# A change to a kernel

A Trainium2 kernel in raw Bass. Each change is traced through the code before it is run; then its result is given, and at the end why.

## The inputs

From the reference program:

~~~python
D_MODEL = 1024
BATCH = 1
SEQ = 512
DEPTH = 2
GRID_W = 64
CTX_LEN = 256
N_MIXERS = 2
N_ATTN_LAYERS = (DEPTH + N_MIXERS - 1) // N_MIXERS
N_RET_LAYERS = DEPTH // N_MIXERS
HEAD_DIM = 64
N_HEADS = D_MODEL // HEAD_DIM
N_KV_HEADS = N_HEADS // 4
GQA_GROUP = N_HEADS // N_KV_HEADS
WINDOW = 128
ATTN_BLOCK = 128
ATTN_PROJ = (N_HEADS + 2 * N_KV_HEADS) * HEAD_DIM
RET_HEADS = D_MODEL // 256
RET_QK_DIM = D_MODEL // RET_HEADS
RET_V_DIM = 2 * D_MODEL // RET_HEADS
RET_VWIDTH = 2 * D_MODEL
RET_CHUNK = 128
RET_PROJ = 2 * D_MODEL + 2 * RET_VWIDTH
D_FF = -(-8 * D_MODEL // (3 * 256)) * 256
ROPE_BASE = 10000.0
EPS = 1e-6
NEG_INF = -1e30
HY_WIDTH = D_MODEL // 4
HY_GROUPS = 4
ATT_WIDTH = D_MODEL // 2
ATT_HEADS = 4
ATT_HEAD_DIM = ATT_WIDTH // (2 * ATT_HEADS)
POOL_WINDOWS = (2, 4, 8, 16)
POOL_WIDTH = D_MODEL - HY_WIDTH - ATT_WIDTH
POOL_GROUP = POOL_WIDTH // len(POOL_WINDOWS)
IN_WIDTH = 3 * HY_WIDTH + 3 * ATT_WIDTH + POOL_WIDTH
ROPE_THETA = 500000.0
def setup_inputs(seed=0):
    out = dict(first_inputs(seed))
    for name, value in second_inputs(seed + 1).items():
        if name != "x":
            out[name + "_2"] = value
    return out
def setup_inputs(seed=0):
    import zlib
    import numpy as np
    out = dict(_drawn_inputs(seed))
    spreads = {}
    factors = {'norm1_g': 4.291,
     'norm2_g': 4.164,
     'attn_q_norm': 8.0,
     'attn_k_norm': 8.0,
     'attn_sink': 8.0,
     'ret_gn_g': 6.874,
     'hy_conv_b_2': 3.981,
     'hy_fb1_2': 5.807,
     'hy_freq1_2': 5.002,
     'hy_fb2_2': 4.341,
     'hy_freq2_2': 5.056,
     'att_lq1_2': 8.0,
     'att_lk1_2': 4.78,
     'att_lk2_2': 9.41,
     'att_subln_g_2': 3.531,
     'pool_b_2': 7.455,
     'pool_scale_2': 3.926,
     'moe_bgc_2': 5.582,
     'moe_bgf_2': 28.236,
     'ple_bg_2': 27.55,
     'att_lq2_2': 3.278}
    for name, (base, spread) in spreads.items():
        noise = np.random.default_rng([zlib.crc32(name.encode()), seed]).standard_normal(out[name].shape)
        drawn = base * np.exp(spread * noise) if base else spread * noise
        out[name] = jnp.asarray(drawn.astype(out[name].dtype))
    for name, factor in factors.items():
        out[name] = (out[name] * factor).astype(out[name].dtype)
    return out
~~~

## The kernel

This version passes the check below. Parts that the changes do not touch are left out, as marked.

~~~python
import itertools
import math
from contextlib import ExitStack
import numpy as np
import concourse.bass as bass
from concourse import mybir
from concourse.alu_op_type import AluOpType as ALU
F32 = mybir.dt.float32
F32R = mybir.dt.float32r
ACT = mybir.ActivationFunctionType
AX = mybir.AxisListType
P = 128
D = 1024
S = 512
# ... lines 15 to 21 left out
NUNIT = (2 * S + 16 * (ROWS - 1)) // ROWS
NQ = -(-NUNIT // 4)
# ... lines 24 to 31 left out
NB = 13056
NR = 18432
# ... lines 34 to 63 left out
class Nothing:
    def then_inc(self, sem, by):
        return self
NOTHING = Nothing()
class Engine:
    def __init__(self, e):
        self.e, self.met, self.at = e, {}, ()
    def wait_ge(self, sem, value):
        if self.met.get(sem.name, 0) < value:
            self.met[sem.name] = value
            if self.e is not None:
                self.e.wait_ge(sem, value)
    def matmul(self, o, w, x, first, last):
        return NOTHING if self.e is None else self.e.matmul(o, w, x, start=first, stop=last)
    def transpose(self, o, x, ident):
        return NOTHING if self.e is None else self.e.transpose(o, x, ident)
    def transpose_first(self, o, x, ident, first):
        return NOTHING if self.e is None else self.e.matmul(o, x, ident, start=first, stop=False, is_transpose=True)
    def activation(self, *a, **k):
        return NOTHING if self.e is None else self.e.activation(*a, **k)
    def tensor_copy(self, *a):
        return NOTHING if self.e is None else self.e.tensor_copy(*a)
    def tensor_tensor(self, *a):
        return NOTHING if self.e is None else self.e.tensor_tensor(*a)
# ... lines 88 to 98 left out
        return NOTHING if self.e is None else self.e.reduce_max(o, x, AX.X, negate=True)
    def reduce_sum(self, o, x):
        return NOTHING if self.e is None else self.e.reduce_sum(o, x, AX.X)
# ... lines 102 to 105 left out
    def dma_start(self, o, i):
        return NOTHING if self.e is None else self.e.dma_start(o, i)
    def dma_if(self, used, o, i):
        return NOTHING if self.e is None else self.e.dma_start(o, i, cond=used)
# ... lines 110 to 121 left out
        return 0 if self.e is None else self.e.value_load(x, min_val=low, max_val=high)
class Signal:
# ... lines 124 to 127 left out
    def done(self, *events, by=1):
        self.n += by
        for event in events:
            self.table[event] = self.n
        return self.sem, by
    def mark(self, event):
        self.table[event] = self.n
    def at(self, event):
        return self.sem, self.value(event)
    def value(self, event):
        return self.table[event] if self.sure else self.table.get(event, 0)
    def now(self):
        return self.sem, self.n
class Ring:
    def __init__(self, aps):
        self.aps, self.n, self.place, self.back, self.before = aps, 0, {}, {}, ()
    def restart(self):
        self.n = 0
    def take(self, name):
        self.place[name] = self.n
        self.n += 1
        return self.of(name)
    def of(self, name):
        return self.aps[self.place.get(name, 0) % len(self.aps)]
# ... lines 152 to 154 left out
    def give(self, name, *counts):
        self.back[self.place.get(name, -1)] = counts
    def behind(self, name, q):
        return self.back.get(self.place[name] + 1 + q - len(self.aps), ())
def build(nc, io, out):
    ctx = ExitStack()
    with ctx:
# ... lines 162 to 164 left out
        def signal(name):
            signals.append(Signal(ctx.enter_context(nc.semaphore(name))))
            return signals[-1]
# ... lines 168 to 170 left out
        XF = sb("XF", [P, NX])
# ... lines 172 to 174 left out
        RTX = nc.alloc_sbuf_tensor_at("RTX", [P, NR], F32, offset=rt_at)
        RTF = RT[:, :].bitcast(F32)
        bf_at = nc.sbuf_base
        BF = sb("BF", [P, NB])
# ... lines 179 to 187 left out
        IDT = sb("IDT", [P, P])
        MEAN = {n: sb(f"MEAN{n}", [P, P]) for n in (128, 512, 1024)}
        BD64 = sb("BD64", [P, P])
        SM = sb("SM", [P, 1100])
# ... lines 192 to 197 left out
        VLX = nc.alloc_sbuf_tensor_at("VLX", [P, 3072], F32, offset=vl_at)
# ... lines 199 to 202 left out
        XS = [XF[:, 0:4096].rearrange("p (k t) -> p k t", k=8), XF[:, 4096:6144].rearrange("p (k t) -> p k t", k=8)]
# ... lines 204 to 212 left out
        HS = [Pair(0, 8, S), Pair(8192, 8, L)]
        XP = [(0, 0, S), (1, S, L)]
# ... lines 215 to 220 stand in the diff
        ada_in = [signal(f"l_a{z}") for z in range(12)]
        unit_in = [[signal(f"l_q{n}{z}") for z in range(2)] for n in range(NQ)]
        in_free, out_free, first_in = signal("s_in"), signal("s_out"), signal("l_first")
        bank = ring([PS[:, i, :] for i in range(8)])
# ... lines 225 to 230 left out
        def scr(i, n=512):
            return SCR[:, i, 0:n]
# ... lines 233 to 235 left out
        EPS6, EPS5, ONE = sm(1), sm(1), sm(1)
        class Weights:
            def __init__(self):
# ... lines 239 to 246 left out
                turn, held = [0, 0], {}
# ... lines 248 to 292 left out
        def load_unit(sp, u):
            name, i = UNITS[u]
            r, b = W.raw[u], W.raw_before[u]
            if b is not None:
                sp.wait_ge(*(pe_done.at(("unit", b)) if W.plain[b] else W.lo_done(b)))
            if (name, i) in (("win1", 0), ("win1", 1)):
                for g in range(6):
                    sp.wait_ge(*got_in[g].at(("g", 0, g // 2)))
            sp.dma_start(W.raw_aps[r], io[name][i]).then_inc(*W.raw_in[r].done(("raw", u), by=16))
        def hi_upto(act, event, last=len(UNITS)):
            while W.high < len(UNITS):
# ... lines 304 to 310 left out
                if W.part_before[u] is not None:
                    act.wait_ge(*pe_done.at(("unit", W.part_before[u])))
# ... lines 313 to 343 left out
        def act_constants(act, name, place, at, event):
            src = io[name]
            act.dma_start(BF[:, at:at + src.shape[1]], src).then_inc(*const_in[place].done(event, by=16))
        def take_bank(pe, name, n=512):
            o = bank.take(name)[:, 0:n]
            for count in bank.empty(name):
                pe.wait_ge(*count)
            return o
# ... lines 352 to 372 left out
        def pe_project_pair(pe, keys, parts, ready):
# ... lines 374 to 376 left out
            for i, k in itertools.product(range(len(parts)), range(8)):
                j = parts[i][0]
                for z, key in enumerate(keys):
                    if i == k == 0:
                        us.append((next_unit(pe), W.u))
                    unit, u = us[z]
# ... lines 383 to 425 left out
        def act_square(act, s, k, j, n, x, *counts):
# ... lines 427 to 429 left out
            act.activation(q, x, ACT.Square).then_inc(*act_done.done(("sq", s, k, j)))
# ... lines 431 to 473 left out
        def act_table(act, function):
            n = next(tables) % 64
            act.activation(TBL[:, n:n + 1], EPS6, function).then_inc(*act_done.done())
        def act_root(act, s, j, n, eps):
# ... lines 478 to 481 left out
            act.activation(r, bank.of(("mean", s, j))[:, 0:n], ACT.Sqrt, bias=eps).then_inc(*act_done.done(("rr", s, j)))
# ... lines 483 to 505 left out
        def act_norm(act, s, k, j, n, B):
            h = h_ring.of(("h", s, k, j))[:, 0:n]
            act.wait_ge(*dve_done.at(("h", s, k, j)))
            act.activation(HS[j].hi[:, k, :], h, ACT.Identity, bias=B[:, k:k + 1]).then_inc(*act_done.done(("hi", s, k, j)))
            if k % 2:
                act.wait_ge(*act_done.now())
                act.activation(h, h, ACT.Identity, bias=B[:, k:k + 1]).then_inc(*act_done.done(("hb", s, k, j)))
# ... lines 513 to 553 left out
        def dve_residual(dve, s, m, parts, gate, before):
            for j, _, n in parts:
# ... lines 556 to 559 left out
                dve.scalar_tensor_tensor(x, bank.of((s, "out", m, j))[:, 0:n], gate(j, m), x, ALU.mult, ALU.add).then_inc(
# ... lines 561 to 587 left out
        def sp_ada(sp, a, b):
            for m in range(a, b):
                if m >= 32:
                    sp.wait_ge(*pe_done.at(("ada", m - 8)))
                elif m >= 24:
                    sp.wait_ge(*pe_done.at(("part", 2, 2, 1)))
                elif m >= 21:
                    sp.wait_ge(*pe_done.at(("ada", m - 5 if m < 23 else 20)))
                elif m >= 12:
                    sp.wait_ge(*pe_done.at(("ada", m - 12)))
                sp.dma_start(ada_slot(m), io["ada0"][m]).then_inc(*ada_in[m % 12].done(("ada", m), by=16))
        def sp_ada1(sp, m):
            sp.wait_ge(*(dve_done.at(("ada1", m - 6)) if m >= 6 else dve_done.at("attention over")))
            sp.dma_start(RING1[m % 6], io["ada1"][m]).then_inc(*ada_in[m % 6].done(("ada1", m), by=16))
# ... lines 602 to 628 left out
        def act_start(act):
            act.dma_start(PRM[:, :], io["prm"]).then_inc(*prm_in.done(by=16))
# ... lines 631 to 773 left out
        def pe_head_pair(pe, keys):
# ... lines 775 to 777 left out
            for z, k in PAIR_ORDER:
                if k == 0:
                    units.append((next_unit(pe), W.u))
                unit, u = units[z]
# ... lines 782 to 1555 left out
        def act_ret(act):
            rms_act(act, "ret", XP, AB[1][0][1], "ff0")
            for h in range(4):
# ... lines 1559 to 1578 left out
                act.activation(CX, DIF[:, 256:896], ACT.Exp, scale=lf, bias=lgL[:, h:h + 1]).then_inc(*act_done.done())
                act.activation(CY, DIF[:, 256:896], ACT.Exp, scale=nlb[:, h:h + 1], bias=lgS[:, h:h + 1]).then_inc(
# ... lines 1581 to 1601 left out
                for e in range(4):
# ... lines 1603 to 1606 left out
                    act.activation(q, OS[e], ACT.Square).then_inc(*act_done.done(("rsq", h, e)))
                hi_upto(act, ("rg", h, 1, 0))
                act.wait_ge(*pe_done.at(("rvar", h)))
                act.activation(RR, bank.of(("rvar", h)), ACT.Sqrt, bias=EPS6).then_inc(*act_done.done(("rroot", h)))
# ... lines 1611 to 1726 left out
        def dve_decays(dve, dl, own):
# ... lines 1728 to 1754 left out
            dve.wait_ge(*const_in["c_a"].at("c_l1"))
        def pool_ret(pool):
# ... lines 1757 to 1767 left out
            for h in range(4):
# ... lines 1769 to 1774 left out
                for half in range(2):
                    for tl in range(6):
                        lo_upto(pool, ("rv", h, half, tl))
                        if (half, tl) == (0, 2):
                            pool.wait_ge(*act_done.at(("M1", h)))
                            pool.tensor_tensor(M1[:, 384:512], M1[:, 384:512], IDT[:, :], ALU.add).then_inc(*pool_done.done())
# ... lines 1781 to 1800 left out
        X = XS[0]
        def pe_layer_norm(pe, s):
# ... lines 1803 to 1806 left out
            pe.matmul(o, MEAN[1024][:, :], X[:, 7, :], False, True).then_inc(*pe_done.done(("mu", s)))
# ... lines 1808 to 1824 left out
        def dve_layer_norm(dve, s, g, b, before):
            dve.wait_ge(*pe_done.at(("mu", s)))
            dve.wait_ge(*dve_done.now())
            for k in range(8):
                dve.tensor_tensor(X[:, k, :], X[:, k, :], bank.of(("mu", s)), ALU.subtract).then_inc(*dve_done.done(("c", s, k)))
# ... lines 1830 to 1843 left out
        def h_stage(i):
            return "ln0" if i == 0 else ("ln2", 0)
        COS2, SIN2 = BF[:, 0:512], BF[:, 512:1024]
        ICN = BF[:, 1024:2048].rearrange("p (a t) -> p a t", a=2)
        ALT = BF[:, 2048:2049]
        pw, lq, wg = BF[:, 2056:2312], BF[:, 2312:2568], BF[:, 2568:2728]
        VK = BF[:, 2728:6824].rearrange("p (a b c) -> p a b c", a=4, b=2)
        q2 = BF[:, 6824:8872].rearrange("p (a t) -> p a t", a=4)
# ... lines 1852 to 1860 stand in the diff
        SPEC = [VLX[:, 0:2048].rearrange("p (n c) -> p n c", n=4), VK[:, :, 0, :]]
        PART = [VLX[:, 2048 + 512 * z:2560 + 512 * z].rearrange("p (z c) -> p z c", z=2) for z in range(2)]
        x0 = XF[:, 3096:4120].rearrange("p (a t) -> p a t", a=2)
        vT = XF[:, 4120:5144].rearrange("p (a t) -> p a t", a=2)
        Y2 = Pair(8192, 8, S)
        rn, la, subg = SM[:, 488:490], SM[:, 490:494], SM[:, 494:495]
# ... lines 1867 to 1874 stand in the diff
        PPART = XF[:, 5144:5656].rearrange("p (z c) -> p z c", z=2)
        HYO = [k2[:, 2, :], k2[:, 3, :]]
        AT2, ON, ORR = [scr(5), scr(7)], [scr(4), scr(6)], [scr(8), scr(8), scr(8), scr(1)]
        OM = [PS[:, b, :] for b in (1, 1, 5, 6)]
        AR = [RTX[:, a + 512 * q:a + 512 * q + 512] for a, n in ((16384, 4), (10240, 2), (14336, 2)) for q in range(n)]
# ... lines 1880 to 1887 left out
        def times(k):
            a = 256 * (k % 2) + k // 2
            return slice(a, a + 255, 2)
# ... lines 1891 to 1894 left out
        def unit_of(name, j):
            return UNITS.index((name, j))
        def turned_at(it):
            return [divmod(it - 6, 4)] if 6 <= it < 18 else []
        def valued_at(it):
            return [divmod(it - 7, 4)] if 7 <= it < 18 else []
# ... lines 1901 to 1916 stand in the diff
                pe_project(pe, ("qk", i, m), 8, XO, h_pair)
            for half in range(2):
# ... lines 1919 to 1921 left out
                pe_done.mark(("unit", W.u - 1))
                pe_done.mark(("unit", W.u))
            for c in range(2):
                for k in range(4):
                    o = take_bank(pe, ("vkT", i, c, k))
                    pe.wait_ge(*dve_done.at(("vT", i)))
# ... lines 1928 to 1933 stand in the diff
                pe_project(pe, ("qk", i, m), 8, XO, h_pair)
            pe_attention2(pe, i)
            pe_done.mark(("h used", h_stage(i)))
            pe_outputs(pe, ("wo", i), 8, XO, lambda k, j: Y2.pair(k), lambda k, j: [pool_done.at(("y", i, k))], OUT_ORDER)
        def pe_hidden(pe, i, z, x):
# ... lines 1939 to 1960 stand in the diff
            pe.wait_ge(*pool_done.at(("vk", i, 3)))
# ... lines 1962 to 1965 left out
        def pe_forward(pe, i, n):
# ... lines 1967 to 1976 left out
            t.then_inc(*pe_done.done(("ft", i, n), *([("unit", at)] if c == 3 else [])))
        def pe_back(pe, i, z):
# ... lines 1979 to 1987 left out
            t.then_inc(*pe_done.done(("back", i, z), *([("unit", at)] if c else [])))
# ... lines 1989 to 2074 left out
            act.activation(Y2.hi[:, k, :], x, ACT.Copy).then_inc(*act_done.done(("y", i, k)))
        def act_mix(act, i):
# ... lines 2077 to 2093 stand in the diff
                act_rot(act, i, m, bank.of(("qk", i, m, 0)))
                bank.give(("qk", i, m, 0), act_done.now())
            for half in range(2):
                for tl in range(4):
                    key = ("vt2", i, half, tl)
                    hi_upto(act, key, unit_of(f"wqa{i}", 1))
# ... lines 2100 to 2104 left out
            for c in range(2):
                for k in range(4):
# ... lines 2107 to 2109 left out
                    act.activation(VK[:, k, 1, c * P:c * P + P], o, ACT.Copy).then_inc(*act_done.done(("vk", i)))
# ... lines 2111 to 2161 left out
            act.dma_start(LTB, io["c_m"]).then_inc(*const_in["c_m"].done(("c_m", i), by=16))
            act.wait_ge(*pe_done.at(("aT", i, 3, 3)))
            for z in range(2):
                act.dma_start(PTS[z], io[f"pt{i}"][:, z, :]).then_inc(*const_in[f"pt{z}"].done(("pt", i), by=16))
            for m in range(8):
                hi_upto(act, ("wo", i, m, 0))
        def act_forward(act, i, n):
            act.wait_ge(*pe_done.at(("ft", i, max(n, 5) if n >= 4 else n)))
# ... lines 2170 to 2184 stand in the diff
            hi_upto(act, ("qk", i, m, 0), last)
            act.wait_ge(*pe_done.at(("qk", i, m, 0)))
# ... lines 2187 to 2195 left out
        def act_output(act, i, h):
# ... lines 2197 to 2205 left out
            act.activation(ORR[h], o, ACT.Square).then_inc(*act_done.done(("osq", i, h)))
        def act_mean(act, i, h):
            act.wait_ge(*pe_done.at(("om", i, h)))
# ... lines 2209 to 2236 stand in the diff
            for c in range(6):
                w = [pc("cw", 18 * i + 6 * k + c) for k in range(3)]
# ... lines 2239 to 2251 left out
            dve.wait_ge(*pool_done.at(("vk", i, 3)))
# ... lines 2253 to 2302 left out
            for c in range(2):
                dve.wait_ge(*pe_done.at(("back", i, 3)))
                dve.tensor_scalar(HYO[c].rearrange("p (t z) -> p z t", z=2), back_bank(c).rearrange("p (z t) -> p z t", z=2),
                                  rn[:, c:c + 1], None, ALU.mult).then_inc(*dve_done.done(("hread", i, c)))
# ... lines 2307 to 2355 left out
        def dve_plus_alpha_h(dve, m, y, held, event):
            x = X[:, m, :]
            dve.scalar_tensor_tensor(x, HS[0].hf[:, m, :], ALPHA, y, ALU.mult, ALU.add).then_inc(*dve_done.done())
            if held is not None:
                bank.give(held, dve_done.now())
# ... lines 2361 to 2373 stand in the diff
            dve.tensor_scalar(k, k, -MAGIC, None, ALU.add).then_inc(*dve_done.done())
            own()
            dve.scalar_tensor_tensor(a, k, -6.28125, a, ALU.mult, ALU.add).then_inc(*dve_done.done())
            own()
            dve.scalar_tensor_tensor(a, k, -(2 * math.pi - 6.28125), a, ALU.mult, ALU.add).then_inc(*dve_done.done())
            own()
            dve.tensor_scalar(a, a, PI, -PI, ALU.min, ALU.max).then_inc(*dve_done.done(("fa", i, z)))
# ... lines 2381 to 2453 left out
        def pool_mix(pool, i):
# ... lines 2455 to 2458 left out
            pool.memset(uh[:, :, 513:514], 0.0).then_inc(*pool_done.done(("edges", i)))
            for m in range(6):
# ... lines 2461 to 2467 stand in the diff
            for c in range(2):
# ... lines 2469 to 2512 left out
        fs, e16 = region(488, 16), region(504, 16)
# ... lines 2514 to 2527 left out
        def act_embed(act, i, m):
# ... lines 2529 to 2534 left out
            act.activation(s, bank.of(key), ACT.Sigmoid, bias=pc("pleb", 8 * i + m)).then_inc(*act_done.done(("sg", i, m)))
# ... lines 2536 to 2549 left out
        def pe_route(pe, i):
# ... lines 2551 to 2553 left out
            gate = take_bank(pe, ("eg", i, 0, 0))
# ... lines 2555 to 2571 left out
            pe.wait_ge(*const_in["c_m"].at(("c_m", i)))
# ... lines 2573 to 2596 left out
        def act_route(act, i):
# ... lines 2598 to 2601 left out
            for z in range(2):
                act.wait_ge(*const_in[f"pt{z}"].at(("pt", i)))
# ... lines 2604 to 2624 left out
        def dve_route(dve, i):
# ... lines 2626 to 2656 left out
            dve.reduce_sum(gw, v4(e16)).then_inc(*dve_done.done())
# ... lines 2658 to 2668 left out
            dve.scalar_tensor_tensor(fs, a1, -1e30, fs, ALU.mult, ALU.add).then_inc(*dve_done.done())
# ... lines 2670 to 2699 left out
            dve.wait_ge(*const_in["c_m"].at(("c_m", i)))
# ... lines 2701 to 2711 left out
            for z, M in enumerate((M1s, M2s)):
                tt(M, M, QQ, ALU.mult)
                own()
                dve.reduce_sum(pos[:, 4 * z:4 * z + 4], v4(M)).then_inc(*dve_done.done())
# ... lines 2716 to 2746 left out
            dve.reduce_sum(found, before).then_inc(*dve_done.done())
# ... lines 2748 to 2756 left out
            dve.reduce_sum(held, after).then_inc(*dve_done.done())
# ... lines 2758 to 2775 left out
            dve.tensor_copy(EXA, turned[:, 4 * NQ:8 * NQ]).then_inc(*dve_done.done(("route", i)))
# ... lines 2777 to 2793 left out
            dve.tensor_tensor(x, x, t, ALU.add).then_inc(*dve_done.done(("x", ("ln2", i), 7)))
            sig_ring.give(("sg", i, 7), dve_done.now())
        def pool_route(pool, i):
# ... lines 2797 to 2803 left out
            for tl in range(4):
                pool.wait_ge(*dve_done.at(("tk", i, tl)))
                pool.wait_ge(*act_done.at(("tk", i, tl)))
                for z in range(2):
                    rows = bass.IndirectOffsetOnAxis(PLACE[:, 4 * z + tl:4 * z + tl + 1], 0)
                    pool.indirect_dma_start(HD, rows, TOK[tl], None).then_inc(*placed.done(("sc", i), by=16))
            for m in range(4, 8):
                pool_embed(pool, i, m)
        EXR, EXA = SM[0:1, 832:832 + 12 * NQ].bitcast(mybir.dt.int32), SM[0:1, 976:976 + 4 * NQ].bitcast(mybir.dt.int32)
        XB = [XF[:, 4096:5120], XF[:, 5120:6144]]
        XT = [flat[:, a:a + 1024].rearrange("p (k t) -> p k t", k=8) for a in (2048, 0)]
# ... lines 2815 to 2821 stand in the diff
            def load(j, z):
                a, size, sem = ((0, 4096, in_free), (4096, 2048, out_free))[z]
                if not z:
                    c = 3 * (j % 4 * NQ + j // 4)
                    unit[j] = (*sp.registers(f"unit{i}_{j}_", EXR[:, c:c + 2], 2, (31, max(PLACES))),
                               sp.value_load(EXR[:, c + 2:c + 3], 1, 2 * NQ + 6))
                row, to, free = unit[j]
                sp.wait_count(sem.sem, free)
                sp.dma_if(row // 16, ALL[:, bass.ds(to + a, size)], io[f"moe{i}"][bass.ds(row % 16, 1), :, a:a + size].rearrange(
                    "a p f -> (a p) f")).then_inc(*unit_in[j // 4][z].done((i, j // 4, z), by=16))
            def units(n):
                return range(4 * n, min(4 * n + 4, NUNIT))
            sp.wait_ge(*dve_done.at(("route", i)))
            sp.wait_ge(*first_in.at(("first", i)))
            for j in units(0):
                load(j, 0)
            for n in range(NQ):
                for j in units(n + 1):
# ... lines 2840 to 2845 stand in the diff
                sp.wait_ge(*pool_done.at(("pt", i, 1)))
            for a, size in ((0, 4096), (4096, 2048)):
                for e in es:
                    sp.dma_start(ALL[:, PLACES[e] + a:PLACES[e] + a + size], io[f"moe{i}"][e, :, a:a + size]).then_inc(
                        *first_in.done(("first", i), by=16))
# ... lines 2851 to 2866 left out
        def dve_copy(dve, i, n, u):
            wait_copy(dve, i, n, u)
            for g in range(2):
                dve.tensor_copy(copies(n, u)[g], ALL[:, bass.ds(dve.at[NQ * g + n] + 1024 * u, 1024)]).then_inc(
# ... lines 2871 to 2907 left out
        def pe_way_out(pe, i, n):
# ... lines 2909 to 2912 left out
            for f in range(2):
                x = AT[n % 2][:, f, :]
                pe_step(pe, i, n, 4 + f, o, [x, x], (f == 0, f == 0), (f == 1, f == 1),
                        [[("eo", i, n, z)] if f else [] for z in range(2)])
        def pe_experts(pe, i):
            pe.wait_ge(*dve_done.at(("route", i)))
            pe.at = pe.registers(f"at{i}_", EXA[:, 0:NQ], NQ, [max(PLACES)] * NQ)
            pe_way_in(pe, i, 0)
            for n in range(NQ):
                if n + 1 < NQ:
# ... lines 2923 to 2928 stand in the diff
        DUMP2 = RTX[:, 14336:15360]
        GATE = [flat[:, 4096 + 128 * tl:4224 + 128 * tl] for tl in range(4)]
# ... lines 2931 to 2948 stand in the diff
                if i and tl % 2 == 0:
                    banks = [take_bank(pe, ("xn", i, tl // 2, n)) for n in range(4)]
                pe.wait_ge(*dve_done.at(("yn", i, tl)))
                for k in range(8):
                    o = banks[k // 2][:, k % 2 * 256 + tl % 2 * P:] if i else banks[k][:, tl * P:]
                    t = pe.transpose(o[:, 0:P], Y[tl][:, k * P:k * P + P], IDT[:, :])
# ... lines 2955 to 2958 left out
        def act_load_block(act, i, n):
            if n < NQ:
# ... lines 2961 to 2964 left out
                act.dma_start(XB[n % 2], HD[n * P:n * P + P, :]).then_inc(*xb_in[n % 2].done(("xb", i, n), by=16))
        def act_turn_block(act, i, n):
            if n == 1:
                act.wait_ge(*dve_done.at(("x", ("ln2", i), 7)))
# ... lines 2969 to 2981 left out
        def act_hidden_turned(act, i, n):
            act.wait_ge(*pe_done.at(("at", i, n)))
            if n >= 2:
                act.wait_ge(*pe_done.at(("eo", i, n - 2, 1)))
# ... lines 2986 to 2988 left out
        def act_way_out(act, i, n):
            if n >= 2:
                act.wait_ge(*ob_out[n % 2].at(("ob", i, n - 2)))
            for z in range(2):
                act.wait_ge(*pe_done.at(("eo", i, n, z)))
                act.activation(OB[n % 2][:, 512 * z:512 * z + 512], bank.of(("eo", i, n, z)), ACT.Copy).then_inc(
# ... lines 2995 to 2997 left out
            act.dma_start(OD[n * P:n * P + P, :], OB[n % 2]).then_inc(*ob_out[n % 2].done(("ob", i, n), by=16))
        def act_experts(act, i):
            act.wait_ge(*dve_done.at(("route", i)))
            act.at = act.registers(f"at{i}_", EXA[:, 3 * NQ:4 * NQ], NQ, [max(PLACES)] * NQ)
            for n, u in STEPS:
# ... lines 3003 to 3005 left out
                elif u == 1 and n >= 2:
                    act_way_out(act, i, n - 2)
                elif u == 3 and n:
                    act_hidden_turned(act, i, n - 1)
                elif u == 5 and n + 1 < NQ:
                    act_way_in(act, i, n + 1)
                    if n + 2 < NQ:
# ... lines 3013 to 3021 stand in the diff
                act.activation(DUMP2, Y[tl], ACT.Square, bias=MU[:, c], accum_out=SSQ[:, c]).then_inc(*act_done.done())
                act.wait_ge(*act_done.now())
                act.activation(ROOT[:, c], SSQ[:, c], ACT.Sqrt, bias=EPS5, scale=1.0 / D).then_inc(
                    *act_done.done(("root2", i, tl)))
# ... lines 3026 to 3032 stand in the diff
        def result_part(eng, done, pair, n):
            eng.wait_ge(*pe_done.at(("xn", 1, pair, n)))
            g, b = ln_parts("ln2", 1)
            for k in (2 * n, 2 * n + 1):
                x = bank.of(("xn", 1, pair, n))[:, k % 2 * 256:k % 2 * 256 + 256]
                o = X[:, k, 256 * pair:256 * pair + 256]
                if done is act_done:
                    t = eng.activation(o, x, ACT.Identity, scale=g[:, k:k + 1], bias=b[:, k:k + 1])
# ... lines 3041 to 3047 left out
        def sp_result(sp):
            for pair, n in [(0, 0), (0, 1), (0, 2), (0, 3), (1, 0), (1, 2), (1, 1), (1, 3)]:
                sp.wait_ge(*(act_done if pair and n < 2 else dve_done).at(("out", pair, n)))
                x = X[:, 2 * n:2 * n + 2, 256 * pair:256 * pair + 256]
                sp.dma_start(out[:, 2 * n:2 * n + 2, 256 * pair:256 * pair + 256], x).then_inc(*result_out.done("all", by=16))
            sp.wait_ge(*result_out.at("all"))
        def dve_experts(dve, i):
# ... lines 3055 to 3066 left out
            def second(tl):
                dve.wait_ge(*got_in[2 * tl + 1].at(("g", i, tl)))
                for z in range(2):
                    c = slice(512 * z, 512 * z + 512)
                    dve.wait_ge(*pe_done.at(("xw", i, tl, z)))
                    dve.scalar_tensor_tensor(Y[tl][:, c], GOT[2 * tl + 1][:, c], w2[:, tl:tl + 1], bank.of(("xw", i, tl, z)),
                                             ALU.mult, ALU.add, SUM[:, 2 * tl + z:2 * tl + z + 1]).then_inc(*dve_done.done())
                    bank.give(("xw", i, tl, z), dve_done.now())
# ... lines 3075 to 3078 left out
            def scale(tl):
                dve.wait_ge(*act_done.at(("root2", i, tl)))
                dve.reciprocal(RSTD[:, tl:tl + 1], ROOT[:, tl:tl + 1]).then_inc(*dve_done.done())
# ... lines 3082 to 3094 stand in the diff
            scale(2)
            if i:
# ... lines 3097 to 3104 left out
        def dve_gates(dve, i):
            for tl in range(4):
                dve.tensor_scalar(GATE[tl], IDT[:, :], w1[:, tl:tl + 1], None, ALU.mult).then_inc(*dve_done.done(("gate", i)))
# ... lines 3108 to 3128 left out
        def pool_experts(pool, i):
            for n in (NQ - 2, NQ - 1):
                pool.wait_ge(*ob_out[n % 2].at(("ob", i, n)))
            pool.wait_ge(*pe_done.at(("xt", i, NQ - 1, 1)))
            for tl, z in ((0, 0), (1, 0), (0, 1), (2, 0), (1, 1), (3, 0), (2, 1), (3, 1)):
                g = 2 * tl + z
                rows = bass.IndirectOffsetOnAxis(PLACE[:, 4 * z + tl:4 * z + tl + 1], 0)
                pool.indirect_dma_start(GOT[g], None, OD, rows).then_inc(*got_in[g].done(("g", i, tl), by=16))
# ... lines 3137 to 3259 left out
    tl = np.linspace(0.0, 1.0, S, dtype=f)[:, None]
# ... lines 3261 to 3344 left out
    for n, (at, w) in PCOLS.items():
# ... lines 3346 to 3394 left out
def kernel(**inputs):
# ... lines 3396 to 3400 left out
    arrays, io = {}, {}
    for name, v in layouts(a).items():
        arrays[f"in_{name}"] = v
        io[name] = nc.dram_tensor(f"in_{name}", v.shape, mybir.dt.from_np(v.dtype), kind="ExternalInput").ap()
# ... lines 3405 to 3409 left out
~~~

## The check

Each version is built for the chip and then run in the instruction-level simulator with its race detector on. The run must end, and the outputs must be finite and agree with the reference within bounds. A version can fail by a data race, a semaphore race, a deadlock, NaN or inf, wrong values, a read of memory that it has not written, or a refusal by the build. The simulator fills memory that was never written with NaN and refuses most reads of bytes that still belong to an earlier tile.

## Change 1, to the kernel above

~~~diff
--- before.py
+++ after.py
@@ -215,6 +215,7 @@
         XO = XP[:1]
         pe_done, act_done, dve_done, pool_done = (signal("s_" + n) for n in ("pe", "act", "dve", "pool"))
         prm_in, x_in, zero_out, placed, result_out = (signal(n) for n in ("l_prm", "l_x", "l_zero", "l_sc", "l_out"))
+        net_in, win_in = signal("l_net"), signal("l_win")
         const_in = {n: signal("l_" + n) for n in ("c_a", "c_f", "c_m", "pt0", "pt1")}
         xb_in, ob_out = ([signal(f"{n}{z}") for z in range(2)] for n in ("l_xb", "l_ob"))
         got_in = [signal(f"l_g{z}") for z in range(8)]
@@ -1852,9 +1853,10 @@
         k2 = BF[:, 8872:10920].rearrange("p (a t) -> p a t", a=4)
         vv = BF[:, 10920:12968].rearrange("p (a t) -> p a t", a=4)
         WIN = BF[:, 6824:8872].rearrange("p (a t) -> p a t", a=4)
-        ZT = BF[0:33, 8872:9384]
-        fws = BF[0:33, 9384:9448], BF[0:64, 9448:9512]
-        fw3 = BF[0:64, 9512:10024]
+        FNET = [BF[:, 8872:10024], VLX[:, 0:1152]]
+        ZT = FNET[0][0:33, 0:512], FNET[1][0:33, 0:512]
+        fws = [(f[0:33, 512:576], f[0:64, 576:640]) for f in FNET]
+        fw3 = [f[0:64, 640:1152] for f in FNET]
         uflat = XF[:, 0:3096]
         uh = uflat.rearrange("p (a t) -> p a t", a=6)
         FP, FQ = ([RTX[:, a + 512 * m:a + 512 * m + 512].rearrange("p (z c) -> p z c", z=2) for m in range(2)] for a in (8192, 12288))
@@ -1867,8 +1869,12 @@
         nlam = la[:, 3:4]
         nm2, ss2, rs2 = (SM[:, 496 + 4 * k:500 + 4 * k] for k in range(3))
         vn, vs, MID = SM[0:1, 512:1024], BF[0:1, 2056:2568], RTX[0:1, 13312:13824]
-        HID = [(scr(0)[0:64, :], scr(1)[0:64, :]), (scr(2)[0:64, :], scr(3)[0:64, :])]
-        FILT, FSQ = [scr(4), scr(6)], [scr(5), scr(7)]
+        FX = [RTX[:, 15360 + 512 * t:15872 + 512 * t] for t in range(6)]
+        FV = [VLX[:, 1152 + 512 * t:1664 + 512 * t] for t in range(3)]
+        HID = [[(scr(0)[0:64, :], scr(1)[0:64, :]), (scr(2)[0:64, :], scr(3)[0:64, :])],
+               [(FX[0][0:64, :], FX[1][0:64, :]), (FX[2][0:64, :], FX[3][0:64, :])]]
+        FILT = [[scr(4), scr(6), scr(4), scr(6)], [FX[4], FX[5], FX[0], FX[1]]]
+        FSQ = [[scr(5), scr(7), scr(5), scr(7)], [FV[0], FV[1], FV[2], FX[2]]]
         ROT = [(scr(0), scr(1)), (scr(2), scr(3))]
         CONV = scr(8)
         POOLED = [(scr(4), scr(5), scr(6)), (scr(7), scr(8), scr(4))]
@@ -1901,16 +1907,19 @@
         def rot_set(m):
             return ROT[int(m >= 4)]
         def pe_mix(pe, i):
-            pe.wait_ge(*const_in["c_f"].at(("c_f", i)))
-            pe.wait_ge(*const_in["c_a"].at(("c_2", i)))
-            pe_hidden(pe, i, 0, ZT)
+            if i == 0:
+                pe.wait_ge(*const_in["c_f"].at(("c_f", i)))
+                pe.wait_ge(*const_in["c_a"].at(("c_2", i)))
+                pe_hidden(pe, i, 0, ZT[i])
             pe_project_pair(pe, [("u", i, 0), ("u", i, 1)], XO, h_ready(h_stage(i)))
-            pe_hidden(pe, i, 1, HID[0][1])
+            if i == 0:
+                pe_hidden(pe, i, 1, HID[i][0][1])
             for m in range(2, 6):
                 pe_project(pe, ("u", i, m), 8, XO, h_pair)
-                if m == 2:
-                    take_bank(pe, ("fsum", i))
-                pe_filter(pe, i, m - 2)
+                if i == 0:
+                    if m == 2:
+                        take_bank(pe, ("fsum", i))
+                    pe_filter(pe, i, m - 2)
             for c in range(2):
                 pe_project(pe, ("pu", i, c), 8, XO, h_pair)
             for m in (0, 4):
@@ -1928,6 +1937,7 @@
                     pe.transpose(o[:, 0:P], vT[:, c, times(k)], IDT[:, :]).then_inc(*pe_done.done(("vkT", i, c, k)))
             for c in range(2):
                 o = take_bank(pe, ("pw", i, c))
+                pe.wait_ge(*const_in["c_a"].at(("c_2", i)))
                 pe.wait_ge(*dve_done.at(("pm", i, c)))
                 pe.matmul(o, pw[:, c * P:c * P + P], POOLED[c][1], True, True).then_inc(*pe_done.done(("pw", i, c)))
             for m in (1, 5, 2, 6):
@@ -1939,22 +1949,31 @@
             o = take_bank(pe, ("fh", i, z))
             if z:
                 pe.wait_ge(*act_done.at(("fs", i, 0)))
-            pe.matmul(o[0:64, :], fws[z], x, True, True).then_inc(*pe_done.done(("fh", i, z)))
+            pe.matmul(o[0:64, :], fws[i][z], x, True, True).then_inc(*pe_done.done(("fh", i, z)))
         def pe_filter(pe, i, k):
             o = take_bank(pe, ("fk", i, k))
             pe.wait_ge(*act_done.at(("fs", i, 1)))
-            pe.matmul(o, HID[1][1][:, times(k)], fw3, True, True).then_inc(*pe_done.done(("fk", i, k)))
+            pe.matmul(o, HID[i][1][1][:, times(k)], fw3[i], True, True).then_inc(*pe_done.done(("fk", i, k)))
             if k:
                 pe_filter_sums(pe, i, k - 1)
             if k == 3:
                 pe_filter_sums(pe, i, 3)
+        def pe_filter_early(pe, k):
+            if k >= 2:
+                pe.wait_ge(*dve_done.at(("fw", 1, k - 2)))
+            pe.wait_ge(*act_done.at(("fs", 1, 1)))
+            pe.matmul(filter_bank(k), HID[1][1][1][:, times(k)], fw3[1], True, True).then_inc(*pe_done.done(("fk", 1, k)))
+        def filter_bank(k):
+            return bank.of(("fh", 1, 1) if k % 2 else ("fk", 1, 0))
+        def filter_sum(i):
+            return bank.of(("fsum", 0)) if i == 0 else filter_bank(0)
         def pe_filter_sums(pe, i, k):
             pe.wait_ge(*act_done.at(("fq", i, k)))
-            o = bank.of(("fsum", i))
+            o = filter_sum(i)
             for c in range(2):
                 for fb in range(2):
                     col = 16 * c + 4 * fb + k
-                    t = pe.matmul(o[:, col:col + 1], FSQ[k % 2][:, fb * 256 + c * P:fb * 256 + c * P + P], ONE, True, True)
+                    t = pe.matmul(o[:, col:col + 1], FSQ[i][k][:, fb * 256 + c * P:fb * 256 + c * P + P], ONE, True, True)
             t.then_inc(*pe_done.done(("fsum", i, k)))
         def pe_alternate(pe, i):
             pe.wait_ge(*act_done.at(("vk", i)))
@@ -2077,17 +2096,20 @@
             act.wait_ge(*const_in["c_a"].at(("c_2", i)))
             act.activation(WG[:, 0, :], wg, ACT.Copy).then_inc(*act_done.done(("wg", i)))
             act.wait_ge(*zero_out.at("all"))
-            act_table(act, ACT.Sin)
-            act_hidden(act, i, 0)
+            if i == 0:
+                act_table(act, ACT.Sin)
+                act_hidden(act, i, 0)
             for m in range(6):
                 hi_upto(act, ("u", i, m, 0))
                 act.wait_ge(*pe_done.at(("u", i, m, 0)))
                 act.activation(uh[:, m, 1:513], bank.of(("u", i, m, 0)), ACT.Copy).then_inc(*act_done.done(("u", i, m)))
                 bank.give(("u", i, m, 0), act_done.now())
-                if m == 1:
+                if i == 0 and m == 1:
                     act_hidden(act, i, 1)
-                elif m >= 2:
+                elif i == 0 and m >= 2:
                     act_filter(act, i, m - 2)
+                    if m == 5:
+                        act_filter_root(act, i)
             for c in range(2):
                 hi_upto(act, ("pu", i, c, 0))
             for m in (0, 4):
@@ -2170,15 +2192,15 @@
             act.activation(SPEC[n // 4][:, n % 4, :], forward_bank(n), ACT.Copy).then_inc(*act_done.done(("ft", i, n)))
         def act_hidden(act, i, z):
             act.wait_ge(*dve_done.at(("fa", i, z)))
-            act.activation(HID[z][1], HID[z][0], ACT.Sin).then_inc(*act_done.done(("fs", i, z)))
+            act.activation(HID[i][z][1], HID[i][z][0], ACT.Sin).then_inc(*act_done.done(("fs", i, z)))
         def act_filter(act, i, k):
             act.wait_ge(*dve_done.at(("fw", i, k)))
-            if k >= 2:
+            if k >= 2 and i == 0:
                 act.wait_ge(*pe_done.at(("fsum", i, k - 2)))
-            act.activation(FSQ[k % 2], FILT[k % 2], ACT.Square).then_inc(*act_done.done(("fq", i, k)))
-            if k == 3:
-                act.wait_ge(*dve_done.at(("rn", i)))
-                act.activation(rn, rn, ACT.Sqrt, bias=EPS6).then_inc(*act_done.done(("rn", i)))
+            act.activation(FSQ[i][k], FILT[i][k], ACT.Square).then_inc(*act_done.done(("fq", i, k)))
+        def act_filter_root(act, i):
+            act.wait_ge(*dve_done.at(("rn", i)))
+            act.activation(rn, rn, ACT.Sqrt, bias=EPS6).then_inc(*act_done.done(("rn", i)))
         def rot_before(i, m):
             return m - 1 if m not in (0, 4) else None
         def act_rot(act, i, m, x, last=len(UNITS)):
@@ -2209,28 +2231,35 @@
             act.activation(ORR[h], OM[h], ACT.Ln, bias=EPS5).then_inc(*act_done.done(("oln", i, h)))
             act.wait_ge(*act_done.now())
             act.activation(ORR[h], ORR[h], ACT.Exp, scale=-0.5).then_inc(*act_done.done(("or", i, h)))
+        def dve_filter(dve, i, k):
+            o = bank.of(("fk", i, k)) if i == 0 else filter_bank(k)
+            dve.wait_ge(*(win_in.at("window") if i else const_in["c_f"].at(("c_f", 0))))
+            dve.wait_ge(*pe_done.at(("fk", i, k)))
+            if k >= 2 and i == 0:
+                dve.wait_ge(*act_done.at(("fq", i, k - 2)))
+                dve.wait_ge(*pool_done.at(("vk", i, k - 2)))
+            dve.tensor_tensor(FILT[i][k], o, WIN[:, k, :], ALU.mult).then_inc(*dve_done.done(("fw", i, k)))
+            if i == 0:
+                bank.give(("fk", i, k), dve_done.now())
+            elif k == 3:
+                bank.give(("fh", 1, 1), dve_done.now())
+        def dve_filter_sum(dve, i):
+            dve.wait_ge(*pe_done.at(("fsum", i, 3)))
+            for c in range(2):
+                dve.reduce_sum(rn[:, c:c + 1], filter_sum(i)[:, 16 * c:16 * c + 8]).then_inc(*dve_done.done(("rn", i)))
+            bank.give(("fsum", 0) if i == 0 else ("fk", 1, 0), dve_done.now())
         def dve_mix(dve, i):
             lam = 0.8 - 0.6 * math.exp(-0.3 * i)
             def own():
                 dve.wait_ge(*dve_done.now())
             dve.wait_ge(*pool_done.at(("lo", h_stage(i), 7, 0)))
-            dve.wait_ge(*const_in["c_f"].at(("c_f", i)))
             dve.wait_ge(*const_in["c_a"].at(("c_2", i)))
-            for z in range(2):
-                dve_hidden(dve, i, z)
-            for k in range(4):
-                dve.wait_ge(*pe_done.at(("fk", i, k)))
-                if k >= 2:
-                    dve.wait_ge(*act_done.at(("fq", i, k - 2)))
-                    dve.wait_ge(*pool_done.at(("vk", i, k - 2)))
-                dve.tensor_tensor(FILT[k % 2], bank.of(("fk", i, k)), WIN[:, k, :], ALU.mult).then_inc(
-                    *dve_done.done(("fw", i, k)))
-                bank.give(("fk", i, k), dve_done.now())
-            dve.wait_ge(*pe_done.at(("fsum", i, 3)))
-            for c in range(2):
-                dve.reduce_sum(rn[:, c:c + 1], bank.of(("fsum", i))[:, 16 * c:16 * c + 8]).then_inc(
-                    *dve_done.done(("rn", i)))
-            bank.give(("fsum", i), dve_done.now())
+            if i == 0:
+                for z in range(2):
+                    dve_hidden(dve, i, z)
+                for k in range(4):
+                    dve_filter(dve, i, k)
+                dve_filter_sum(dve, i)
             dve.wait_ge(*act_done.at(("rn", i)))
             dve.reciprocal(rn, rn).then_inc(*dve_done.done())
             dve.wait_ge(*pool_done.at(("edges", i)))
@@ -2361,13 +2390,14 @@
             dve.wait_ge(*dve_done.now())
             dve.scalar_tensor_tensor(x, HS[0].lf[:, m, :], ALPHA, x, ALU.mult, ALU.add).then_inc(*dve_done.done(event))
         def dve_hidden(dve, i, z):
-            a, k = HID[z]
+            a, k = HID[i][z]
             fb, fr = pc(("fb1", "fb2")[z], i)[0:64, :], pc(("fr1", "fr2")[z], i)[0:64, :]
             def own():
                 dve.wait_ge(*dve_done.now())
             dve.wait_ge(*pe_done.at(("fh", i, z)))
             dve.tensor_scalar(a, bank.of(("fh", i, z))[0:64, :], fb, fr, ALU.add, ALU.mult).then_inc(*dve_done.done())
-            bank.give(("fh", i, z), dve_done.now())
+            if (i, z) != (1, 1):
+                bank.give(("fh", i, z), dve_done.now())
             own()
             dve.tensor_scalar(k, a, 1.0 / (2 * math.pi), MAGIC, ALU.mult, ALU.add).then_inc(*dve_done.done())
             own()
@@ -2461,7 +2491,7 @@
                 lo_upto(pool, ("u", i, m, 0))
                 if m >= 2:
                     k = m - 2
-                    a, b = FILT[k % 2][:, 0:256], FILT[k % 2][:, 256:512]
+                    a, b = FILT[i][k][:, 0:256], FILT[i][k][:, 256:512]
                     pool.wait_ge(*dve_done.at(("fw", i, k)))
                     pool.tensor_tensor(VK[:, k, 0, 256:512], a, b, ALU.add).then_inc(*pool_done.done())
                     pool.tensor_tensor(VK[:, k, 1, 256:512], a, b, ALU.subtract).then_inc(*pool_done.done(("vk", i, k)))
@@ -2815,7 +2845,7 @@
         AT = [flat[:, 1024 + 256 * z:1280 + 256 * z].rearrange("p (k t) -> p k t", k=2) for z in range(2)]
         HV = [flat[:, 3072 + 256 * z:3328 + 256 * z] for z in range(2)]
         OB = [RTX[:, 6144 + 1024 * z:7168 + 1024 * z] for z in range(2)]
-        GOT = [BF[:, 2728 + 1024 * z:3752 + 1024 * z] for z in range(4)] + [BF[:, 10024:11048], BF[:, 11048:12072]] + XB
+        GOT = [RTX[:, 8192 + 1024 * z:9216 + 1024 * z] for z in range(6)] + XB
         COPIES = [[RTX[:, 14336 + 1024 * z:15360 + 1024 * z] for z in range(3)], [RTX[:, 17408:18432], RAW[:, 0, :], RAW[:, 1, :]]]
         def sp_experts(sp, i):
             unit = {}
@@ -2840,6 +2870,11 @@
                     load(j, 0)
                 for j in units(n):
                     load(j, 1)
+            if i == 0:
+                sp.wait_ge(*pe_done.at(("unit", unit_of("ple0", 9))))
+                sp.dma_start(FNET[1][0:64, :], io["c_f1"][0:64, 2048:3200]).then_inc(*net_in.done("net", by=16))
+                sp.wait_ge(*pe_done.at(("eo", 0, NQ - 1, 1)))
+                sp.dma_start(BF[:, 6824:8872], io["c_f1"][:, 0:2048]).then_inc(*win_in.done("window", by=16))
         def sp_first_experts(sp, i, es):
             sp.wait_ge(*pe_done.at(("wo", i, 7, 0)))
             if es[0]:
@@ -2923,6 +2958,9 @@
                     pe_way_in(pe, i, n + 1)
                 else:
                     pe_turn_hidden(pe, i, n)
+                    if i == 0:
+                        pe.wait_ge(*net_in.at("net"))
+                        pe_hidden(pe, 1, 0, ZT[1])
                 pe_way_out(pe, i, n)
             pe_end(pe, i)
         Y = [flat[:, 1024 * tl:1024 * tl + 1024] for tl in range(4)]
@@ -2931,18 +2969,48 @@
         SUM = SM[:, 548:556]
         MU, SSQ, ROOT, RSTD = (SM[:, 528 + 4 * n:532 + 4 * n] for n in range(4))
         def pe_end(pe, i):
-            pe.wait_ge(*dve_done.at(("x", ("ln2", i), 7)))
-            for tl in range(4):
+            def turn(tl):
                 for z in range(2):
-                    o = take_bank(pe, ("xw", i, tl, z))
                     for q in range(4):
-                        pe.transpose_first(o[:, q * P:q * P + P], X[:, 4 * z + q, tl * P:tl * P + P], IDT[:, :], q == 0)
-            pe.wait_ge(*dve_done.at(("gate", i)))
-            for tl in range(4):
+                        pe.transpose_first(bank.of(("xw", i, tl, z))[:, q * P:q * P + P], X[:, 4 * z + q, tl * P:tl * P + P],
+                                           IDT[:, :], q == 0)
+            def take(tl):
+                for z in range(2):
+                    take_bank(pe, ("xw", i, tl, z))
+            def gated(tl):
+                pe.wait_ge(*dve_done.at(("gate", i)))
                 pe.wait_ge(*got_in[2 * tl].at(("g", i, tl)))
                 for z in range(2):
                     pe.matmul(bank.of(("xw", i, tl, z)), GATE[tl], GOT[2 * tl][:, 512 * z:512 * z + 512], False, True).then_inc(
                         *pe_done.done(("xw", i, tl, z)))
+            pe.wait_ge(*dve_done.at(("x", ("ln2", i), 7)))
+            if i == 0:
+                for tl in range(3):
+                    take(tl)
+                    if tl < 2:
+                        turn(tl)
+                pe_hidden(pe, 1, 1, HID[1][0][1])
+                turn(2)
+                take_bank(pe, ("fk", 1, 0))
+                pe_filter_early(pe, 0)
+                pe_filter_early(pe, 1)
+                gated(0)
+                pe_filter_early(pe, 2)
+                pe_filter_early(pe, 3)
+                gated(1)
+                gated(2)
+                pe.wait_ge(*dve_done.at(("fw", 1, 2)))
+                for k in range(4):
+                    pe_filter_sums(pe, 1, k)
+                take(3)
+                turn(3)
+                gated(3)
+            else:
+                for tl in range(4):
+                    take(tl)
+                    turn(tl)
+                for tl in range(4):
+                    gated(tl)
             if i == 0:
                 banks = [take_bank(pe, ("xn", i, k)) for k in range(8)]
             for tl in range(4):
@@ -3013,9 +3081,19 @@
                         act_turn_block(act, i, n + 2)
             act_hidden_turned(act, i, NQ - 1)
             act_way_out(act, i, NQ - 2)
+            if i == 0:
+                act_table(act, ACT.Sin)
             act_way_out(act, i, NQ - 1)
+            if i == 0:
+                act_hidden(act, 1, 0)
+                act_hidden(act, 1, 1)
             act_table(act, ACT.Sqrt)
             for tl in range(4):
+                if i == 0 and tl < 2:
+                    act_filter(act, 1, 2 * tl)
+                    act_filter(act, 1, 2 * tl + 1)
+                if i == 0 and tl == 3:
+                    act_filter_root(act, 1)
                 c = slice(tl, tl + 1)
                 act.wait_ge(*act_done.now())
                 act.wait_ge(*dve_done.at(("mu2", i, tl)))
@@ -3026,7 +3104,6 @@
                 if i == 0 and tl == 2:
                     for g in range(8):
                         act.wait_ge(*got_in[g].at(("g", i, g // 2)))
-                    act_constants(act, "c_f1", "c_f", 6824, ("c_f", 1))
                     act_constants(act, "c_21", "c_a", 0, ("c_2", 1))
             if i == 0:
                 hi_upto(act, ("eo", i, NQ - 1, 1), unit_of("win1", 1))
@@ -3082,13 +3159,23 @@
                 dve.wait_ge(*dve_done.now())
                 dve.tensor_scalar(Y[tl], Y[tl], MU[:, tl:tl + 1], RSTD[:, tl:tl + 1], ALU.add, ALU.mult).then_inc(
                     *dve_done.done(("yn", i, tl)))
+            if i == 0:
+                for z in range(2):
+                    dve_hidden(dve, 1, z)
+                for k in range(2):
+                    dve_filter(dve, 1, k)
             second(0)
             mean(0)
+            if i == 0:
+                for k in range(2, 4):
+                    dve_filter(dve, 1, k)
             second(1)
             mean(1)
             scale(0)
             second(2)
             mean(2)
+            if i == 0:
+                dve_filter_sum(dve, 1)
             scale(1)
             second(3)
             mean(3)
~~~

### Trace

Step 1. Inventory of the hunks.
- Signals: new `net_in` and `win_in`.
- Views: `FNET[1]` is VLX 0:1152. `FX[t]` is RTX 15360+512t, t 0..5. `FV` is VLX 1152:2688. `HID`, `FILT`, `FSQ` gain a layer index.
- `pe_mix`: the filter network runs only for i == 0; a wait on `("c_2", i)` is added before `pw`.
- New `pe_filter_early`, `filter_bank`, `filter_sum`; `act_filter_root` is split out.
- ACT and DVE mix: layer 1's filter work is removed; `dve_filter` and `dve_filter_sum` are new; `dve_hidden` holds bank `("fh",1,1)`.
- Pool reads `FILT[i][k]`.
- `GOT` moves from BF to RTX 8192:14336, plus XB.
- SP: two DMAs at the end of `sp_experts(0)`.
- PE: `pe_hidden(pe, 1, 0, ZT[1])` goes before the last `pe_way_out`; `pe_end` is rearranged.
- ACT and DVE expert tails gain the layer 1 filter. `c_f1` leaves ACT's constants.

Step 2. Shapes of the constants. Layer 0 reads from BF 8872: 512 + 64 + 64 + 512 = 1152 columns, the same addresses as before (8872, 9384, 9448, 9512). For layer 1, `c_f1[0:64, 2048:3200]` is 1152 columns and 64 rows; `ZT[1]` reads 33 rows, `fws[1][1]` and `fw3[1]` 64. Columns 0:2048 go to BF 6824:8872, which is `WIN`. FX ends at 15360 + 3072 = 18432 = NR, and FV at 2688 of 3072. All of it fits, and every byte read is written by one of the two DMAs.

Step 3. Can SP and PE block each other? SP issues `net` after `pe_done.at(("unit", unit_of("ple0", 9)))` and after the last expert loads. PE waits for `net` after the last hidden turn and before the last way out. SP asks for `("eo", 0, NQ - 1, 1)` only after issuing `net`. No cycle. Whether anything else occupies VLX at that time lies in omitted lines.

Step 4. Banks in `pe_end(0)`. Takes: xw 0,0 through 2,1 (six), `("fh",1,1)`, `("fk",1,0)`; eight in all. Odd k reuses the fh bank, after `fs 1 1`, which follows DVE's read. k = 2 waits for `fw 0` and k = 3 for `fw 1`. The sums go to the fk bank after `fw 2`. `take(3)` then needs the banks of xw 0,0 and 0,1, released by `second(0)`. Each is released before it is retaken. The fk bank is given by `dve_filter_sum` and the fh bank at k == 3, ahead of the eight `xn` takes.

Step 5. Deadlock by hand. DVE runs hidden 0,1; filter 0,1; second 0; filter 2,3; second 1; scale 0; second 2; sum; scale 1; second 3. PE runs early 0,1; gated 0; early 2,3; gated 1,2; sums; gated 3. ACT squares 0,1, then root2 0; squares 2,3, then root2 1; root2 2; then the filter root before root2 3. `gated(1)` does not need ACT. The sums need fq 3, which needs fw 3, produced after second 0. The root needs `rn`, which DVE writes after mean 2. Every wait has an earlier producer.

Step 6. Accumulation. `transpose_first` opens each xw bank at q == 0, and `gated` adds with start False. The filter matmuls in between use other banks, so their start flags clear nothing of xw. This holds under the per-bank zero region rule that the Trainium skill gives on its PSUM page.

Step 7. `GOT` in RTX 8192:14336. OB is 6144:8192 and DUMP2 is 14336:15360, so neither touches it. If an expert place lies there, Pool waits for `ob_out` of block NQ-1, and that DMA is issued after ACT waited for eo of NQ-1. All expert weight reads are then over. Layer 1 uses of the range depend on the turned output, downstream of `gated` and `second`.

Step 8. Filter buffers among themselves. `FILT[1][2]` = FX0 and `FILT[1][3]` = FX1 replace HID data. Sine 0 read FX0 and the second hidden matmul read FX1; `fk 1 2` follows `fs 1 1` and that matmul, and DVE waits for it. `FSQ[1][3]` = FX2 is written by ACT after its wait for `fw 1 3`, which follows `fk 1 3` and so `fs 1 1`, the sine that read it. These reuses are ordered.

Step 9. FX against `COPIES`. `COPIES[0]` is RTX 14336:15360, 15360:16384, 16384:17408. `COPIES[1]` starts with 17408:18432. FX0 and FX1 are exactly the bytes of `COPIES[0][1]`. When is that copy last read? `dve_copy` writes `copies(n, u)[g]` for g 0 and 1, and way out steps are `pe_step(pe, i, n, 4 + f, ...)` for f 0 and 1. Two sets that alternate by step put one of steps 4 and 5 in `COPIES[0]`. The selector itself is omitted.

Step 10. PE's tail in layer 0 is: turn hidden, `pe_hidden(pe, 1, 0, ZT[1])`, `pe_way_out(NQ - 1)`. The count for `("fh", 1, 0)` is therefore reached before the last way out matmuls read their copies. DVE's answer is `dve.wait_ge(*pe_done.at(("fh", i, z)))`, then `dve.tensor_scalar(a, ...)` with `a` = FX0, then `k` = FX1. That wait covers only PE work up to fh. The way out matmuls are behind it and read 15360:16384.

Step 11. Does another printed DVE wait close this? `second(0)` waits for `got_in`, which implies eo of NQ-1, but it comes after `dve_hidden`. `dve_filter` waits for `win_in`, also after eo, yet it too comes after both hidden calls. ACT's sine follows `act_way_out(NQ - 1)`, but it is a reader; DVE writes first. DVE having written the last copies itself only proves they are written, not that PE has read them. `GATE` is in `flat` 4096:4608, apart from XT, AT and HV, so it supplies no evident reason for an eo wait. Lines 3055 to 3066 and the step loop are left out, and a wait on the last eo there would order the pair.

Step 12. Remaining places. The WIN load waits for the last eo, so expert reads in BF are over. Pool's later read of FX4 and FX5 comes before the AR use of those bytes by program stage, though the exact AR wait is omitted. `rn` lies at SM 488:490; MU and SUM lie at 528 and above. `pw` has its own constants wait.

Step 13. Weighing. Banks, waits and shapes agree. The weak point is DVE's write to FX0 and FX1 (RTX 15360:16384) against PE's last way out read of `COPIES[0][1]`, with no printed line ordering it. The forecast is a data race there, with the reservation that an omitted DVE wait on the last eo would turn it into a pass.

Verdict before the run: it fails with a data race (chance of passing: 42 in 100).

### Result

The version failed with a data race.

~~~text
RaceCondition: Single-core race (core 0)
READ(RTX_49) without proper synchronization with prior op WRITE(RTX_49) which is DVE instruction #1737, but this READ is only synchronized with DVE instructions through #1734.
Prior Instruction I-32940 : DVE TensorScalarPtr wait:S[s_pe]>=1281 out=[dt.float32@RTX_49_set+15360:[[18432, 64], [1, 512]]] in=[dt.float32@PS_set+2048:[[4096, 64], [1, 512]], dt.float32@PRM_set+321:[[392, 64], [1, 1]], dt.float32@PRM_set+319:[[392, 64], [1, 1]]] op0=AluOpType.add reverse0=False op1=AluOpType.mult reverse1=False apply_transpose=False is_tensor_scalar_addr=False is_scalar_tensor_tensor=False is_tensor_tensor_scan=False negate_second_output=False  update:S[s_dve]++1
Current Instruction I-25157 :  PE Matmult out=[dt.float32@PS_set+264704:[[4096, 32], [1, 512]]] in=[dt.float32@RTX_49_set+15360:[[18432, 128], [1, 512]], dt.float32@SCR_set+1344:[[4608, 128], [1, 32]]] start_tensor_calc=True stop_tensor_calc=False tile_size=(128, 32) tile_position=(0, 64) 
~~~

## Trying a fix

Steps 9 to 11 found this: the write is `dve_hidden(dve, 1, 0)` into `FX[0]`, RTX 15360:15872, after `s_pe` 1281. The read is `pe_way_out`, with `AT[1]` at SCR 1344 and partition 64 of bank 5 as output. DVE must wait for the last `eo`.

~~~diff
--- before.py
+++ after.py
@@ -3161,4 +3161,5 @@
                     *dve_done.done(("yn", i, tl)))
             if i == 0:
+                dve.wait_ge(*pe_done.at(("eo", 0, NQ - 1, 1)))
                 for z in range(2):
                     dve_hidden(dve, 1, z)
~~~

The last `eo` count follows every way out read, so `FX[0]` to `FX[5]` are free of copies before DVE writes. PE needs nothing of this filter work before `eo`: the bank of `("fh", 1, 0)` is retaken only eight takes later, at `("xw", 0, 2, 1)`. The copies likely precede this point on DVE. The remaining risk is a second race in VLX or RTX, or in the new `GOT` place, whose other users are partly left out. Chance of passing: 73 in 100.

The patched version passed the check.

The run confirms that no other fault stops the check once DVE waits for the last `eo`; the patched version was not run on a chip. It cures the fault and keeps the early filter. It gives up the overlap of layer 1's first hidden stage on DVE with the last way out. Calling `pe_hidden(pe, 1, 0, ZT[1])` after `pe_way_out` is another place, untested. That the copies precede the wait on DVE rested on left-out lines.

## Why change 1 failed

A wait orders only the PE work up to the count it names, and the Trainium skill's overview says engines synchronize only through semaphores. Before the change layer 1's hidden stages wrote their scratch in SCR, in `dve_mix(dve, 1)`, after the experts, so the weight copies in RTX were not touched. On a chip the way out could multiply by overwritten weights; not run.

The trace in hindsight. The forecast was right, and by the true cause; steps 9 and 10 decided it and hold. One clause of step 11 is false: ACT's sine is not only a reader, since `act_hidden` reads `HID[1][0][0]` (`FX[0]`) and writes `HID[1][0][1]` (`FX[1]`). It follows `act_way_out(act, i, NQ - 1)`, which waits for the last eo, so that write is ordered and the verdict does not change.

Step 9 rested on the omitted copy selector and step 11 on the omitted start of `dve_experts`. The message settles both: the way out with `f == 0` reads RTX 15360, and no hidden DVE wait orders it. Step 12's order of `FX[4]`, `FX[5]` against `AR`, and step 7's on `GOT`, rested partly on left-out lines; the patched version keeps both placements, and the check accepts them.

To carry over. When work is inserted ahead of a stage and its scratch reuses buffers that the stage still reads, check that the engine that writes the scratch has waited, directly or through another engine, for a count that covers the last of those reads. The inserted instruction's own completion does not cover what its engine does after it.
